# A change to a kernel

A Trainium2 kernel in raw Bass. Each change is traced through the code before it is run; then its result is given, and at the end why.

## The inputs

From the reference program:

~~~python
D_MODEL = 1024
BATCH = 1
SEQ = 512
DEPTH = 1
D_MIX = D_MODEL
D_A = D_MIX // 2
D_B = D_MIX - D_A
CHUNK = 128
H_A = 4
HD_A = D_A // H_A
H_B = 4
HD_B = D_B // H_B
CONV_W = 31
D_FF = 4 * D_MODEL
IN_COLS = 2 * D_A + 2 * D_B
EPS = 1e-6
HEAD_DIM = 64
DSA_HEADS = 8
DIFF_HEADS = 4
DIFF_DIM = 64
IDX_HEADS = 8
IDX_DIM = 64
TOPK_MAX = 256
D_FF_2 = 4 * D_MODEL
ROPE_THETA = 10000.0
Q_BLOCK = 128
NEG = -1e30
DSA_W = DSA_HEADS * HEAD_DIM
DIFF_W = DIFF_HEADS * 2 * DIFF_DIM
MIX_W = DSA_W + DIFF_W
IN_SIZES = (DSA_W, DSA_W, DSA_W,
            IDX_HEADS * IDX_DIM, IDX_DIM, IDX_HEADS,
            DIFF_W, DIFF_W, DIFF_W)
IN_COLS_2 = int(sum(IN_SIZES))
SPLIT_POINTS = tuple(int(v) for v in np.cumsum(IN_SIZES)[:-1])
f32 = jnp.float32
_drawn_inputs = setup_inputs
def setup_inputs(seed=0):
    out = dict(first_inputs(seed))
    for name, value in second_inputs(seed + 1).items():
        if name != "x":
            out[name + "_2"] = value
    return out
def setup_inputs(seed=0):
    import zlib
    import numpy as np
    out = dict(_drawn_inputs(seed))
    spreads = {}
    factors = {'sgu_ln_g': 9.54,
     'sgu_ln_b': 23.607,
     'conv_ln_b': 3.391,
     'g_post_mix_2': 3.989,
     'g_pre_mlp_2': 12.617,
     'g_post_mlp_2': 45.136,
     'g_diff_sub_2': 12.129,
     'lambda_q1_2': 43.528,
     'lambda_k1_2': 200.0,
     'lambda_q2_2': 2.781,
     'sgu_b': 3.059}
    for name, (base, spread) in spreads.items():
        noise = np.random.default_rng([zlib.crc32(name.encode()), seed]).standard_normal(out[name].shape)
        drawn = base * np.exp(spread * noise) if base else spread * noise
        out[name] = __import__('jax').numpy.asarray(drawn.astype(out[name].dtype))
    for name, factor in factors.items():
        out[name] = (out[name] * factor).astype(out[name].dtype)
    return out
~~~

## The kernel

This version passes the check below. Parts that the changes do not touch are left out, as marked.

~~~python
from contextlib import ExitStack
import math
import numpy as np
import concourse.bass as bass
from concourse import mybir
F32 = mybir.dt.float32
F32R = mybir.dt.float32r
ALU = mybir.AluOpType
ACT = mybir.ActivationFunctionType
P = 128
D = 1024
S = 512
KT = D // P
TB = S // P
FF = 4 * D
FT = FF // P
FH = FT // 2
TAPS = 31
# ... lines 19 to 23 left out
HD = 64
TOPK = 128
DIFF_HEADS = 4
EPS = 1e-6
NEG = -1e30
TAKEN = -3e38
LAM_INIT = 0.8 - 0.6 * math.exp(0.0)
# ... lines 31 to 37 stand in the diff
PLAIN = 8
C_GLU = 0
C_V = C_GLU + 8
C_U = C_V + 4
C_OUT1 = C_U + 4
C_FF1 = C_OUT1 + 8
C_IDXK = C_FF1 + 4 * FH
# ... lines 45 to 51 left out
C_FF2 = C_OUT2 + 8
CHUNKS = C_FF2 + 4 * FH
# ... lines 54 to 89 left out
LATER = slice(P, S)
# ... lines 91 to 130 left out
def build(nc, a):
    ctx = ExitStack()
    with ctx:
# ... lines 134 to 142 left out
        def sem(name):
            return ctx.enter_context(nc.semaphore(name))
        x = sb("x", [P, KT, S])
        xh_at = place[0]
        xh = sb("xh", [P, KT, S], F32R)
        xl_at = place[0]
        xl = sb("xl", [P, KT, S], F32R)
        raw = [sb(f"raw{i}", [P, 1024]) for i in range(SLOTS)]
        wh_at = place[0]
        wh = [sb(f"wh{i}", [P, 1024], F32R) for i in range(SLOTS)]
        wl_at = place[0]
        wl = [sb(f"wl{i}", [P, 1024], F32R) for i in range(SLOTS)]
# ... lines 155 to 158 left out
        ident = sb("ident", [P, P])
# ... lines 160 to 163 left out
        eps = sb("eps", [P, TB])
        cols = sb("cols", [P, NCOLS])
        rb = sb("rb", [P, S])
        ss = sb("ss", [P, S])
        sq = [sb(f"sq{i}", [P, S]) for i in range(2)]
        sd = sb("sd", [P, 8])
# ... lines 170 to 195 left out
        half = FH // 2 * S * 4
# ... lines 197 to 215 left out
        ym = at("ym", [P, KT, S], F32, uh_at + 8192)
# ... lines 217 to 243 left out
        bank = [ctx.enter_context(nc.psum_tensor(f"bank{i}", [P, S], F32)) for i in range(8)]
        NB = bank[7]
# ... lines 246 to 255 left out
        x4_bank = [bank[4], bank[5], bank[6]]
# ... lines 257 to 261 left out
        high_ready, split_ready, chunk_done = sem("high_ready"), sem("split_ready"), sem("chunk_done")
# ... lines 263 to 265 left out
        sums_done, totals_ready, sd_ready, rn_ready, bc_done, bc_used = (
            sem("sums_done"), sem("totals_ready"), sem("sd_ready"), sem("rn_ready"), sem("bc_done"), sem("bc_used"))
        xh_ready, xl_ready, sq_ready, sq_added = sem("xh_ready"), sem("xl_ready"), sem("sq_ready"), sem("sq_added")
        x1_ready, part_done, conv_pool = sem("x1_ready"), sem("part_done"), sem("conv_pool")
        x1_kept, tap_ready, first_even_done = sem("x1_kept"), sem("tap_ready"), sem("first_even_done")
        evacuated, down_out = sem("evacuated"), sem("down_out")
# ... lines 272 to 290 left out
        gain_ready, second_mean, lam_dots, x3_ready = (
            sem("gain_ready"), sem("second_mean"), sem("lam_dots"), sem("x3_ready"))
        tables_scaled, rope_step, rope_ready = sem("tables_scaled"), sem("rope_step"), sem("rope_ready")
        rope_moved = [sem("rope_moved_even"), sem("rope_moved_odd")]
        ki_ready, ki_moved, wi_transposed, wnat_ready = (
            sem("ki_ready"), sem("ki_moved"), sem("wi_transposed"), sem("wnat_ready"))
        logit_done, relu_out, score_step, top_step = (
            sem("logit_done"), sem("relu_out"), sem("score_step"), sem("top_step"))
        scores_done, shifted, exp_done, probs_ready, turned, pT_ready, pv_done, o_kept = (
# ... lines 300 to 307 stand in the diff
        x4_saved = [sem(f"x4_saved{i}") for i in range(4)]
        first_squares, first_bias, first_gained, last_squares, last_root, last_factor, last_gained, first_scaled = (
            sem("first_squares"), sem("first_bias"), sem("first_gained"), sem("last_squares"), sem("last_root"),
            sem("last_factor"), sem("last_gained"), sem("first_scaled"))
        result, pool_result, stored = sem("result"), sem("pool_result"), sem("stored")
        def pair_buffer(p, i):
            j = 2 * (place_in(p) % 2) + i
            return (sq[0], sq[1], ss, pair_buffer3[run_of(p)])[j][:]
# ... lines 316 to 319 left out
        def product_bank(p, i):
            return bank[(7 * place_in(p) + i + run_of(p) // 3) % 5][:, EARLY]
        def col(name, k, n=1):
            return cols[:, COLS[name] + k:COLS[name] + k + n]
        block = ctx.enter_context(nc.Block())
        @block.sync
        def _(sp):
# ... lines 327 to 335 left out
            def load_rounds(first, last):
                with sp.Fori(first, last) as i:
                    for c in range(SLOTS):
                        sp.wait_ge(split_ready, i * SLOTS + (c - SLOTS + 1))
                        sp.dma_start(raw[c][:], stream[bass.ds(i * SLOTS + c, 1), :, :].rearrange("a p n -> (a p) n")
                                     ).then_inc(raw_loaded[c], 16)
            def load(n):
                sp.wait_ge(split_ready, n - SLOTS + 1)
# ... lines 344 to 394 left out
        def _(pool):
            nc.gpsimd.memset(ident[:], 0.0).then_inc(consts_ready, 1)
# ... lines 397 to 408 left out
            nc.gpsimd.memset(eps[:], EPS).then_inc(consts_ready, 1)
            nc.gpsimd.memset(gpad[:, :, 0:PAD], 0.0).then_inc(consts_ready, 1)
            def high(c):
                nc.gpsimd.tensor_scalar(wh[c][:], raw[c][:], 1.0, 1.0, ALU.mult, ALU.mult).then_inc(high_ready, 1)
            def low(c):
                nc.gpsimd.tensor_tensor(wl[c][:], raw[c][:], wh[c][:].bitcast(F32), ALU.subtract
                                        ).then_inc(split_ready, 1)
            pool.wait_ge(half_loaded, 16)
            for i in range(4):
# ... lines 418 to 425 left out
                nc.gpsimd.tensor_tensor(wl[0][:, quarter], raw[0][:, quarter], wh[0][:, quarter].bitcast(F32),
                                        ALU.subtract).then_inc(half_split if i < 3 else split_ready, 1)
            pool.wait_ge(raw_loaded[1], 16)
            nc.gpsimd.tensor_scalar(wh[1][:, 512:], raw[1][:, 512:], 1.0, 1.0, ALU.mult, ALU.mult).then_inc(high_ready, 1)
# ... lines 430 to 477 left out
            def conv_merge(h):
# ... lines 479 to 482 left out
                else:
# ... lines 484 to 488 left out
                    nc.gpsimd.tensor_tensor(conv_p[:], conv_p[:], conv_a[:, 1], ALU.add).then_inc(conv_merged, 1)
            def x4_squares():
                done = 5 * KT
                pool.wait_ge(sq_ready, done + 2)
                nc.gpsimd.tensor_tensor(ss[:], sq[0][:], sq[1][:], ALU.add).then_inc(sq_added, 2)
                for k in range(2, KT):
                    pool.wait_ge(sq_ready, done + k + 1)
                    pool.wait_ge(sq_added, done + k)
                    nc.gpsimd.tensor_tensor(ss[:], ss[:], sq[k % 2][:], ALU.add).then_inc(sq_added, 1)
# ... lines 498 to 509 left out
            def split_pair(p):
# ... lines 511 to 519 left out
                nc.gpsimd.tensor_scalar(high_a[:], a[:], 1.0, 1.0, ALU.mult, ALU.mult).then_inc(high_ready, 1)
                pool.wait_ge(high_ready, n + 1)
                nc.gpsimd.tensor_tensor(low_a[:, 0:512], a[:, 0:512], high_a[:, 0:512].bitcast(F32), ALU.subtract)
                nc.gpsimd.tensor_tensor(low_a[:, 512:], a[:, 512:], high_a[:, 512:].bitcast(F32), ALU.subtract
                                        ).then_inc(split_ready, 1)
# ... lines 525 to 529 left out
                nc.gpsimd.tensor_tensor(low_b[:, 0:512], b[:, 512:], high_b[:, 0:512].bitcast(F32), ALU.subtract
                                        ).then_inc(split_ready, 1)
            def split_pairs(run):
                for p in pairs_of(run):
                    split_pair(p)
                n0, f0 = chunk_of(p) + 2, tile_pair(p) + 2
                for c in range(SLOTS):
# ... lines 537 to 540 left out
                    else:
                        pool.wait_ge(chunk_done, n0)
# ... lines 543 to 576 left out
        def _(pe):
# ... lines 578 to 582 left out
            def chunk_transposed(s, out, mh, ml, operand=None, tiles0=0, start=True, stop=True, hooks={},
                                 tokens=slice(0, S)):
                for k in range(8):
                    if operand is not None:
                        pe.wait_ge(operand[0], operand[1] + k + 1)
                    ks = slice(k * P, k * P + P)
                    last = three(out, wh[s][:, ks], wl[s][:, ks], mh[:, tiles0 + k, tokens], ml[:, tiles0 + k, tokens],
# ... lines 590 to 593 left out
            def group_natural(n0, b0, before, between=()):
                for j in range(4):
                    s = (n0 + j) % SLOTS
                    pe.wait_ge(split_ready, n0 + j + 1)
                    for t in range(TB):
# ... lines 599 to 602 left out
                        for kk in range(2):
                            k = 2 * j + kk
                            ws = slice(kk * 512, kk * 512 + 512)
                            mm(out, xh[:, k, ts], wh[s][:, ws], start=k == 0, stop=False)
                            mm(out, xh[:, k, ts], wl[s][:, ws], start=False, stop=False)
                            last = mm(out, xl[:, k, ts], wh[s][:, ws], start=False, stop=k == 7)
                        if j == 3 and t < 3:
                            last.then_inc(natural_done, 1)
# ... lines 611 to 621 stand in the diff
                        pe.wait_ge(xh_ready, tiles0 + k + 1)
                        if n0 + c == 0 and k in (0, 2):
                            pe.wait_ge(half_split, k // 2 + 1)
                        if k == (4 if n0 + c == 0 else 0):
                            pe.wait_ge(split_ready, n0 + c + 1)
                        if k == 0 and evacuated_before is not None:
                            pe.wait_ge(evacuated, evacuated_before + c + 1)
                        mm(bank[b][:], wh[s][:, ks], xh[:, k], start=k == 0, stop=False)
                        mm(bank[b][:], wl[s][:, ks], xh[:, k], start=False, stop=False)
                    for c, b in enumerate(banks):
                        k = turn - lag * c
                        if not 0 <= k < 8:
                            continue
                        s = (n0 + c) % SLOTS
                        pe.wait_ge(xl_ready, tiles0 + k + 1)
                        last = mm(bank[b][:], wh[s][:, k * P:k * P + P], xl[:, k], start=False, stop=k == 7)
                        if k == 7:
                            last.then_inc(chunk_done, 1)
                    if between is not None:
                        between(turn)
            def norm_sums(i, src, which, ready, count, src2=None):
                if i >= 1:
                    pe.wait_ge(bc_used, i)
                pe.wait_ge(ready, count)
                for t in range(TB):
                    if i in TURNED_NORMS:
                        last = nc.tensor.transpose(NB[:, t * P:t * P + P], src[:, t * P:t * P + P], ident[:])
                    else:
                        last = mm(NB[:, t:t + 1], src[:, t * P:t * P + P], inv[:, which:which + 1],
                                  start=True, stop=True)
                if src2 is not None:
                    for t in range(TB):
                        last = mm(NB[:, 4 + t:5 + t], src2[:, t * P:t * P + P], inv[:, which:which + 1],
                                  start=True, stop=True)
                last.then_inc(sums_done, 1)
            def head_sums(h):
# ... lines 658 to 662 left out
                pe.wait_ge(head_sq, 5 + h)
                pe.wait_ge(eps_scaled, h + 1)
                mm(NB[:, at:at + TB], ident[:], scaled_eps[:, TB * h:TB * h + TB], start=True, stop=False)
                for t in range(TB):
                    last = mm(NB[:, at + t:at + t + 1], sq[h % 2][:, t * P:t * P + P], inv[:, 1:2],
                              start=False, stop=t == TB - 1)
# ... lines 669 to 679 stand in the diff
                last.then_inc(sums_done, 1)
            def spread(out, r):
                for t in range(TB):
                    last = nc.tensor.transpose(out[:, t * P:t * P + P], r[:, t:t + 1].to_broadcast([P, P]), ident[:])
                return last
            def norm_spread(i):
                pe.wait_ge(rn_ready, i + 1)
                r = rn1[:] if i == 6 else rn[:, 4:8] if i in (9, 11) else rn[:, 0:4]
                spread(NB, r).then_inc(bc_done, 1)
# ... lines 689 to 702 left out
            def mix_weight_sums():
                pe.wait_ge(sguw_masked, 1)
                pe.wait_ge(bc_used, 1)
                mm(NB[:], ones[:], sguw[:].rearrange("p a b -> p (a b)"), start=True, stop=True).then_inc(mix_sums, 1)
# ... lines 707 to 712 left out
            def first_chunk():
                for k in range(KT):
                    ks = slice(k * P, k * P + P)
                    if k == 6:
                        pe.wait_ge(split_ready, 1)
                    elif k % 2 == 0:
                        pe.wait_ge(half_split, k // 2 + 1)
                    pe.wait_ge(xh_ready, k + 1)
                    mm(bank[0][:], wh[0][:, ks], xh[:, k], start=k == 0, stop=False)
                    mm(bank[0][:], wl[0][:, ks], xh[:, k], start=False, stop=False)
                    pe.wait_ge(xl_ready, k + 1)
                    last = mm(bank[0][:], wh[0][:, ks], xl[:, k], start=False, stop=k == KT - 1)
                last.then_inc(chunk_done, 1)
            def chunk_highs_first(c, between=None):
# ... lines 727 to 738 left out
                pe.wait_ge(split_ready, c + 1)
# ... lines 740 to 748 left out
            pe.wait_ge(split_ready, 4)
            chunk_transposed(3, bank[3][:], xh, xl, hooks={1: lambda: norm_spread(0)})
            for n in range(C_GLU + 4, C_V):
                pe.wait_ge(split_ready, n + 1)
# ... lines 753 to 757 left out
            for m in range(4):
                n = C_U + m
                pe.wait_ge(split_ready, n + 1)
# ... lines 761 to 766 left out
            def out1_first(o):
                n = C_OUT1 + o // 2
                if o % 2 == 0:
                    pe.wait_ge(split_ready, n + 1)
# ... lines 771 to 784 left out
            def out1_heads(o, ks):
                for k in ks:
                    c, i = divmod(3 * o + k, 8)
                    n = C_OUT1 + 4 + c
                    pe.wait_ge(split_ready, n + 1)
# ... lines 790 to 799 left out
            def out1_last(o):
                n = C_OUT1 + 7
                if o == 0:
                    pe.wait_ge(split_ready, n + 1)
# ... lines 804 to 806 left out
                if o >= 4:
                    pe.wait_ge(xl_ready, KT + o - 3)
                ws = slice(o * P, o * P + P)
                last = three(bank[X1_BANKS[o % 4]][:], wh[n % SLOTS][:, ws], wl[n % SLOTS][:, ws], uh[:, 7], ul[:, 7],
# ... lines 811 to 828 left out
            for o in range(4):
                out1_heads(o, range(2, 3))
            norm_spread(4)
            for o in range(4, 8):
                out1_heads(o, range(3))
            for o in range(4):
# ... lines 835 to 841 stand in the diff
                    pe.wait_ge(evacuated, e0 + c - 3)
                    hooks = {0: lambda: norm_sums(i, ss, 0, sq_added, squares)} if c == 5 else {}
                    chunk_transposed((c0 + c) % SLOTS, bank[c % 4][:], xh, xl, hooks=hooks)
            def product(out, slot, part, mh, ml):
                for k in range(4):
                    ks = slice(512 * part + k * P, 512 * part + k * P + P)
                    last = three(out, wh[slot][:, ks], wl[slot][:, ks], mh(k), ml(k), k == 0, k == 3)
                return last
            def pair(p):
# ... lines 851 to 855 left out
                pe.wait_ge(split_ready, n + 1)
# ... lines 857 to 862 left out
                product(out[0], slot[0], 0, lambda k: xh[:, k, EARLY], lambda k: xl[:, k, EARLY]
# ... lines 864 to 870 left out
                product(out[1], slot[0], 1, lambda k: xh[:, 4 + k, EARLY], lambda k: xl[:, 4 + k, EARLY]
# ... lines 872 to 899 left out
                pe.wait_ge(split_ready, n + 2)
# ... lines 901 to 906 left out
            def feed_forward(h, c0):
# ... lines 908 to 914 left out
                for c in range(4):
                    o, kk = divmod(c, 2)
                    pe.wait_ge(split_ready, dn0 + c + 1)
# ... lines 918 to 922 left out
                with pe.Fori(1, 4) as r:
                    for c in range(4):
                        o, kk = divmod(c, 2)
                        pe.wait_ge(split_ready, r * 4 + (dn0 + c + 1))
# ... lines 927 to 933 left out
            def project(n, u, operand=None, hooks={}, tokens=slice(0, S)):
                pe.wait_ge(split_ready, n + 1)
# ... lines 936 to 959 left out
            project(C_QI, 1, hooks={0: lambda: norm_sums(6, ss, 0, sq_added, 4 * KT, src2=ss2), 6: lambda: norm_spread(6)},
                    tokens=LATER)
# ... lines 962 to 1067 left out
            def step(n):
# ... lines 1069 to 1083 left out
                if n in SPREAD_AT and SPREAD_AT[n] == 3:
                    pe.wait_ge(xl_ready, 3 * KT + 3)
# ... lines 1086 to 1094 left out
            def out2(m, ks):
                n = C_OUT2 + 4 + m
                pe.wait_ge(split_ready, n + 1)
                if m == 0 and ks[0] == 0:
                    pe.wait_ge(xl_ready, 3 * KT + 4 + 3)
# ... lines 1100 to 1118 left out
            def rows_group(n0, h, d):
# ... lines 1120 to 1122 left out
                for j in range(tail):
                    n = n0 + j
                    s = n % SLOTS
                    pe.wait_ge(split_ready, n + 1)
# ... lines 1127 to 1149 left out
                for t in range(TB):
                    ts = slice(t * P, t * P + P)
                    for j in range(tail, 8):
                        s = (n0 + j) % SLOTS
                        pe.wait_ge(split_ready, n0 + j + 1)
                        for kk in range(2):
                            f = 2 * j + kk
                            ws = slice(kk * 512, kk * 512 + 512)
                            mm(bank[t][:], uh[:, f, ts], wh[s][:, ws], start=False, stop=False)
                            mm(bank[t][:], uh[:, f, ts], wl[s][:, ws], start=False, stop=False)
                            last = mm(bank[t][:], ul[:, f, ts], wh[s][:, ws], start=False, stop=f == 15)
                    if tail < 8:
                        last.then_inc(rows_done, 1)
            for h in range(2):
                if h == 0:
                    feed_first(C_FF2, E_FF2, 4 * KT, 13, 6 * KT)
                for p in pairs_of(2 + h):
                    pair(p)
                for d in range(2):
                    rows_group(C_FF2 + 2 * FH * h + FH + 8 * d, h, d)
        @block.scalar
        def _(act):
# ... lines 1172 to 1175 left out
            A(soft[:, 0:1], eps[:, 0:1], ACT.Sqrt).then_inc(table_loaded, 1)
            def norm_sd(i):
                if i in TURNED_NORMS:
                    act.wait_ge(totals_ready, TURNED_NORMS.index(i) + 1)
                    A(sd[:, 0:TB], totals[:], ACT.Sqrt, scale=1.0 / D, bias=eps[:, 0:1]).then_inc(sd_ready, 1)
                    return
                act.wait_ge(sums_done, i + 1)
# ... lines 1183 to 1189 stand in the diff
            squares = [0]
            def square(src, scale=1.0):
                i = squares[0]
                if i >= 2:
                    act.wait_ge(sq_added, i - 1)
                A(sq[i % 2][:], src, ACT.Square, scale=scale).then_inc(sq_ready, 1)
# ... lines 1196 to 1198 left out
            for k in range(KT):
                act.wait_ge(x_loaded[k], 16)
                A(xh[:, k], x[:, k], ACT.Copy, scale=col("norm1", k)).then_inc(xh_ready, 1)
                if k == 3:
                    act.wait_ge(raw_loaded[0], 16)
                    A(wh[0][:, 512:], raw[0][:, 512:], ACT.Copy).then_inc(high_ready, 1)
            act.wait_ge(raw_loaded[1], 16)
            A(wh[1][:, 0:512], raw[1][:, 0:512], ACT.Copy).then_inc(scalar_high, 1)
# ... lines 1207 to 1219 left out
            def head_in(h):
# ... lines 1221 to 1225 left out
                A(cm[:, h % 2], bank[4][:], ACT.Copy).then_inc(cm_ready, 1)
            def head_out(h):
# ... lines 1228 to 1236 left out
                A(uh[:, 4 + h], out[:], ACT.Copy).then_inc(mixb_high, 1)
# ... lines 1238 to 1240 left out
            def v_gelu(t):
# ... lines 1242 to 1245 left out
                A(vg[:, t], bank[t][:], ACT.Gelu, scale=rn1[:, t:t + 1]).then_inc(evacuated, 1)
            def a_high(h):
                act.wait_ge(mix_used, h + 1)
                A(uh[:, h], bank[h][:], ACT.Copy).then_inc(mixa_high, 1)
            def conv_start(j):
                act.wait_ge(glu_ready, j + 1)
                for t in (first_tap[j], first_tap[j] + 1):
                    acc, before = chain_of[j, t], [t0 for t0 in (TAPS - 2, TAPS - 1) if chain_of[j - 1, t0] == chain_of[j, t]]
                    act.wait_ge(conv_step, turn_of[j - 1, before[0]] + 1)
                    src, w = gpad[:, j, t:t + S], col("conv_w", j * TAPS + t)
                    if t == first_tap[j]:
                        A(conv_acc[acc][:], src, ACT.Identity, scale=w, bias=col("conv_b", j)).then_inc(conv_started, 1)
                    else:
                        A(conv_acc[acc][:], src, ACT.Copy, scale=w).then_inc(conv_started, 1)
            def tap(t):
# ... lines 1261 to 1265 left out
                A(out[:], gpad[:, 3, t:t + S], ACT.Copy, scale=col("conv_w", 3 * TAPS + t)).then_inc(tap_ready, 1)
# ... lines 1267 to 1277 left out
            A(mvs[:, :, 2:3], mvs[:, :, 1:2], ACT.Sqrt, bias=eps[:, 0:1]).then_inc(v_std, 1)
            act.wait_ge(v_factor, 1)
            for t in range(TB):
                A(vg[:, t], vg[:, t], ACT.Identity, scale=mvs[:, t, 3:4], bias=mvs[:, t, 4:5]).then_inc(v_normed, 1)
# ... lines 1282 to 1302 left out
            A(soft[:, 0:1], eps[:, 0:1], ACT.Sqrt).then_inc(table_loaded, 1)
# ... lines 1304 to 1306 left out
            A(soft[:, 0:1], eps[:, 0:1], ACT.Sqrt).then_inc(table_loaded, 1)
# ... lines 1308 to 1424 left out
            A(wnat[:, 1:].rearrange("p a b -> p (a b)"), bank[6][:, 32:P], ACT.Copy).then_inc(wnat_ready, 1)
# ... lines 1426 to 1436 left out
            def natural(dst, n0, before):
                for t in range(TB):
                    if t < 3:
                        act.wait_ge(natural_done, before + t + 1)
                    else:
                        act.wait_ge(chunk_done, n0 + 4)
                    A(dst[:, t], bank[(1 + t) % 4][:], ACT.Copy, scale=rn1[:, t:t + 1]).then_inc(evacuated, 1)
# ... lines 1444 to 1464 left out
            def keep_turned(n):
# ... lines 1466 to 1473 left out
                for e in turns_of(n):
                    act.wait_ge(turned, turns_to(n - 1) + e + 1)
                    A(pT[n % 2][e][:, 0:N], bank[turn_bank[e]][:, 0:N], ACT.Copy).then_inc(pT_ready, 1)
            def keep_output(h):
# ... lines 1478 to 1483 left out
                A(kept[h][:], bank[1 if h == 3 else 6][:], ACT.Copy).then_inc(o_kept, 1)
                act.wait_ge(o_kept, h + 1)
                A(sq[h % 2][:], kept[h][:], ACT.Square).then_inc(head_sq, 1)
            def head_roots(n):
                act.wait_ge(sums_done, n // 8 * 2 + 7)
                A(sd[:, 0:8], NB[:, 0:8], ACT.Sqrt).then_inc(sd_ready, 1)
            def step(n):
                if 0 <= n < TILES:
                    keep_turned(n)
                if n in HIGH_AT:
# ... lines 1494 to 1496 left out
                    A(xh[:, 4 + h], kept[h][:] if h < 2 else NB[:], ACT.Copy).then_inc(xh_ready, 1)
# ... lines 1498 to 1502 left out
                for piece in pieces_at(n):
                    o, k = divmod(piece, 4)
                    if k == 3:
# ... lines 1506 to 1509 left out
                        A(ym[:, o], bank[(2, 7)[o % 2]][:], ACT.Copy).then_inc(evacuated, 1)
# ... lines 1511 to 1514 left out
                if n > DIFF_TILES + TB and n % TB == 1 or n == TILES:
                    pair = (n - DIFF_TILES - 1) // TB - (n != TILES)
                    act.wait_ge(pv_done, DIFF_TILES + TB * (pair + 1))
                    A(xh[:, pair], bank[(6, 1)[pair % 2]][:], ACT.Copy).then_inc(xh_ready, 1)
            for n in range(-2, TILES + 1):
                step(n)
            A(soft[:, 0:1], eps[:, 0:1], ACT.Sqrt).then_inc(table_loaded, 1)
            for k in range(KT):
                act.wait_ge(evacuated, E_OUT2 + 8 + k + 1)
                if k == 0:
                    act.wait_ge(sums_done, 11)
                square(ym[:, k])
                if k == KT - 1:
                    norm_sd_last(12)
                A(ym[:, k], ym[:, k], ACT.Copy, scale=col("post_mix", k)).then_inc(ym_gained, 1)
            def keep_x4(k):
# ... lines 1531 to 1538 stand in the diff
                    square(x[:, k - 1])
            keep_x4(KT - 1)
            act.wait_ge(x4_kept, KT)
            square(x[:, KT - 1])
            act.wait_ge(xl_ready, 5 * KT)
            scaled_parts(4, "pre_mlp")
            plain_tiles(C_FF2, 2 * FH, 13, 4, pairs_of(2)[0], "pre_mlp")
# ... lines 1546 to 1554 left out
            act.wait_ge(chunk_done, C_FF2 + 2 * FH)
            pair_tiles(3)
            act.wait_ge(chunk_done, C_FF2 + 3 * FH)
# ... lines 1558 to 1563 left out
            for t in range(TB):
                act.wait_ge(down_out, 16 + 2 * TB + t + 1)
                A(tmp[t][:], y0[:, t], ACT.Square, scale=row_scale[:, t:t + 1], accum_out=row_squares[:, t:t + 1]).then_inc(first_squares, 1)
            def last_rows(t):
                act.wait_ge(last_added, t + 1)
                A(tmb[t][:], y1[:, t], ACT.Square, scale=row_scale[:, t:t + 1],
# ... lines 1570 to 1572 left out
                A(sd[:, t:t + 1], row_squares[:, 4 + t:5 + t], ACT.Sqrt, scale=row_weight_mean[:, t:t + 1],
                  bias=row_bias[:, t:t + 1]
                  ).then_inc(last_root, 1)
            def first_rows(t):
                act.wait_ge(last_factor, t + 1)
                act.wait_ge(first_gained, t + 1)
                A(y0[:, t], y0[:, t], ACT.Copy, scale=row_factor[:, t:t + 1]).then_inc(first_scaled, 1)
# ... lines 1580 to 1584 left out
        def _(dve):
# ... lines 1586 to 1591 left out
            def mul(out, p, q):
                return V.tensor_tensor(out, p, q, ALU.mult)
            squares = [0]
            lows = [0]
            def add_square(acc, first, out=None):
# ... lines 1597 to 1600 left out
                else:
                    dve.wait_ge(sq_added, i)
                    V.tensor_tensor((acc if out is None else out)[:], acc[:], sq[i % 2][:], ALU.add).then_inc(sq_added, 1)
                squares[0] += 1
            def low_part(k, src, gain):
                dve.wait_ge(xh_ready, lows[0] + 1)
                V.scalar_tensor_tensor(out=xl[:, k], in0=src, scalar=gain, in1=xh[:, k].bitcast(F32),
                                       op0=ALU.mult, op1=ALU.subtract).then_inc(xl_ready, 1)
                lows[0] += 1
            def low_of(k, src):
                dve.wait_ge(xh_ready, lows[0] + 1)
                V.tensor_tensor(xl[:, k], src, xh[:, k].bitcast(F32), ALU.subtract).then_inc(xl_ready, 1)
# ... lines 1613 to 1623 left out
            def norm_factor(i, keep=None):
                dve.wait_ge(sd_ready, i + 1 if i < 8 else i - 1)
                if i:
                    dve.wait_ge(bc_done, i)
                V.reciprocal(rn[:, 0:TB], sd[:, 0:TB]).then_inc(rn_ready, 1)
# ... lines 1629 to 1636 left out
            for k in range(KT):
                dve.wait_ge(sq_ready, k + 1)
                if k == 0:
                    V.tensor_copy(ss[:], sq_bank[0][:]).then_inc(sq_added, 1)
                else:
                    dve.wait_ge(sq_added, k)
                    V.tensor_tensor(ss[:], sq_bank[k % 2][:], ss[:], ALU.add).then_inc(sq_added, 1)
# ... lines 1644 to 1648 left out
            def value(j):
                dve.wait_ge(chunk_done, C_GLU + 2 * j + 1)
                mul(gpad[:, j, PAD:], bank[(2 * j) % 4][:], rb[:]).then_inc(evacuated, 1)
            def gate(j):
                dve.wait_ge(chunk_done, C_GLU + 2 * j + 2)
                mul(tmp[j][:], bank[(2 * j + 1) % 4][:], rb[:]).then_inc(evacuated, 1)
            def glu(j):
                dve.wait_ge(sig_ready, j + 1)
                mul(gpad[:, j, PAD:], gpad[:, j, PAD:], tmb[j][:]).then_inc(glu_ready, 1)
            steps = [0]
            def conv(taps):
                for i in range(steps[0], steps[0] + taps):
# ... lines 1661 to 1663 left out
                    src, w = gpad[:, j, t:t + S], col("conv_w", j * TAPS + t)
# ... lines 1665 to 2144 left out
            def shift(n):
# ... lines 2146 to 2150 left out
                for e in range(2):
                    slot = 2 * (n % 3) + e
                    dve.wait_ge(scores_done, 2 * (n + (tb == 0)) + e + 1)
                    V.tensor_tensor_reduce(out=probs[slot][:, 0:N], in0=bank[4 + e][:, score_columns(n)], in1=m,
                                           scale=-ATT_SCALE, scalar=3e38, op0=ALU.add, op1=ALU.min,
                                           accum_out=soft[:, slot:slot + 1]).then_inc(shifted, 1)
            def normalise(n):
# ... lines 2158 to 2164 left out
                if diff:
# ... lines 2166 to 2169 left out
                    V.scalar_tensor_tensor(out=p, in0=probs[slot + 1][:, 0:N], scalar=soft[:, f + 1:f + 2],
                                           in1=p, op0=ALU.mult, op1=ALU.add).then_inc(probs_ready, 1)
                    if tb == TB - 1:
                        totals = sums0[:, n - 3:n + 1]
                        V.scalar_tensor_tensor(out=scaled_eps[:, n - 3:n + 1], in0=totals, scalar=EPS, in1=totals,
                                               op0=ALU.mult, op1=ALU.mult).then_inc(eps_scaled, 1)
                else:
                    for e in range(2):
# ... lines 2178 to 2180 left out
                        V.tensor_scalar(p, p, soft[:, f + e:f + e + 1], None, ALU.mult).then_inc(probs_ready, 1)
            def head_factors(b):
                dve.wait_ge(sd_ready, 9 + b)
                dve.wait_ge(bc_done, 8 + 2 * b)
                V.reciprocal(rn[:, 0:8], sd[:, 0:8]).then_inc(rn_ready, 2)
            def step(n):
                if 0 <= n < TILES:
                    normalise(n)
                if n in LOW_AT:
                    h = LOW_AT[n]
                    if h == 2:
                        dve.wait_ge(xl_ready, 3 * KT + 2)
                        lows[0] += 2
                    dve.wait_ge(xh_ready, lows[0] + 1)
                    V.tensor_tensor(xl[:, 4 + h], NB[:], xh[:, 4 + h].bitcast(F32), ALU.subtract).then_inc(xl_ready, 1)
# ... lines 2196 to 2212 left out
                if n in SPREAD_AT:
                    h = SPREAD_AT[n]
                    dve.wait_ge(bc_done, 9 + h)
                    V.scalar_tensor_tensor(out=kept[h][:] if h < 2 else NB[:], in0=kept[h][:], scalar=diff_gain[:],
                                           in1=NB[:], op0=ALU.mult, op1=ALU.mult).then_inc(bc_used, 1)
# ... lines 2218 to 2244 left out
            for k in range(KT):
# ... lines 2246 to 2248 left out
                    dve.wait_ge(even_out_done, 4 + k // 2 + 1)
                V.tensor_tensor(ym[:, k], bank[OUT2_BANKS[k % 4]][:], ym[:, k], ALU.add).then_inc(evacuated, 1)
                if 0 < k < KT - 1:
                    add_square(bank[4], k == 1)
                if k == KT - 2:
                    add_square(bank[4], False, ss)
# ... lines 2255 to 2263 stand in the diff
                mul(x4_bank[k % 3][:], ym[:, k], NB[:]).then_inc(y_scaled if k < KT - 1 else bc_used, 1)
            def x4_sum(k):
# ... lines 2266 to 2286 stand in the diff
            link(mul(row_scale[:], rn[:, 0:TB], rn[:, 0:TB]))
            link(mul(row_weight[:], row_scale[:], row_scale[:]))
            link(V.reciprocal(row_weight[:], row_weight[:]))
            V.tensor_scalar(row_weight_mean[:], row_weight[:], 1.0 / D, None, ALU.mult).then_inc(row_scaled, 1)
            pair_run(2)
            def rows_out(n0, done0, i):
                if i < 3:
                    dve.wait_ge(rows_done, done0 + i + 1)
                else:
                    dve.wait_ge(chunk_done, n0 + 8)
# ... lines 2297 to 2302 left out
            for t in range(TB):
                rows_out(C_FF2 + FH, 0, t)
# ... lines 2305 to 2313 left out
            for i, t in enumerate(ROW_ORDER[1]):
                rows_out(C_FF2 + FH + 8, 3, i)
# ... lines 2316 to 2319 left out
            for t in range(TB):
                rows_out(C_FF2 + 3 * FH, 6, t)
                dve.wait_ge(down_out, 16 + TB + t + 1)
                V.tensor_tensor(y0[:, t], bank[4 + t][:], y0[:, t], ALU.add).then_inc(down_out, 1)
# ... lines 2324 to 2326 left out
            mul(row_bias[:], row_bias[:], row_weight[:]).then_inc(first_bias, 1)
            for t in range(TB):
                mul(y0[:, t], y0[:, t], post[:, 0:512]).then_inc(first_gained, 1)
            dve.wait_ge(x4_moved, 16 * TB)
            for t in range(TB):
                dve.wait_ge(rows_done, 9 + t + 1)
                V.tensor_tensor(y1[:, t], bank[t][:], y1[:, t], ALU.add).then_inc(last_added, 1)
                dve.wait_ge(last_added, t + 1)
                mul(bank[t][:], y1[:, t], post[:, 512:]).then_inc(last_gained, 1)
                dve.wait_ge(last_root, t + 1)
                V.reciprocal(row_factor[:, t:t + 1], sd[:, t:t + 1]).then_inc(last_factor, 1)
                dve.wait_ge(last_gained, t + 1)
                dve.wait_ge(last_factor, t + 1)
                V.scalar_tensor_tensor(out=x4rows[:, t, 512:], in0=bank[t][:], scalar=row_factor[:, t:t + 1],
                                       in1=x4rows[:, t, 512:], op0=ALU.mult, op1=ALU.add).then_inc(result, 1)
            V.scalar_tensor_tensor(out=x4rows[:, 3, 0:512], in0=y0[:, 3], scalar=row_factor[:, 3:4],
                                   in1=x4rows[:, 3, 0:512], op0=ALU.mult, op1=ALU.add).then_inc(result, 1)
# ... lines 2344 to 2406 left out
~~~

## The check

Each version is built for the chip and then run in the instruction-level simulator with its race detector on. The run must end, and the outputs must be finite and agree with the reference within bounds. A version can fail by a data race, a semaphore race, a deadlock, NaN or inf, wrong values, a read of memory that it has not written, or a refusal by the build. The simulator fills memory that was never written with NaN and refuses most reads of bytes that still belong to an earlier tile.

## Change 1, to the kernel above

~~~diff
--- before.py
+++ after.py
@@ -31,7 +31,7 @@
 IDX_SCALE = (8 ** -0.5) * (64 ** -0.5)
 ATT_SCALE = 64 ** -0.5
 SLOTS = 4
-WARM_MIDDLE = 3
+WARM_MIDDLE = 2
 Q = S // 2
 EARLY = slice(0, Q)
 LATE = slice(Q, S)
@@ -300,8 +300,8 @@
             sem("scores_done"), sem("shifted"), sem("exp_done"), sem("probs_ready"), sem("turned"),
             sem("pT_ready"), sem("pv_done"), sem("o_kept"))
         lam_exp, eps_scaled = sem("lam_exp"), sem("eps_scaled")
-        ym_gained, y_scaled, x4_ready, x4_kept = (
-            sem("ym_gained"), sem("y_scaled"), sem("x4_ready"), sem("x4_kept"))
+        ym_gained, y_scaled, x4_ready, x4_kept, x4_begun, x4_half_high = (
+            sem("ym_gained"), sem("y_scaled"), sem("x4_ready"), sem("x4_kept"), sem("x4_begun"), sem("x4_half_high"))
         post_loaded, x4_turned, x4_moved, rows_done, last_added = (
             sem("post_loaded"), sem("x4_turned"), sem("x4_moved"), sem("rows_done"),
             sem("last_added"))
@@ -611,11 +611,24 @@
                     last.then_inc(chunk_done, 1)
                     for stage in between[j:j + 1]:
                         stage()
-            def several(n0, banks, tiles0, between=None, evacuated_before=None, lag=0):
+            def high_halves(n0, banks, tiles0, evacuated_before):
+                for tokens in (EARLY, LATE):
+                    if tokens is EARLY:
+                        pe.wait_ge(x4_half_high, 1)
+                    else:
+                        pe.wait_ge(xh_ready, tiles0 + 1)
+                    for c, b in enumerate(banks):
+                        s = (n0 + c) % SLOTS
+                        if tokens is EARLY:
+                            pe.wait_ge(split_ready, n0 + c + 1)
+                            pe.wait_ge(evacuated, evacuated_before + c + 1)
+                        mm(bank[b][:, tokens], wh[s][:, 0:P], xh[:, 0, tokens], start=tokens is EARLY, stop=False)
+                        mm(bank[b][:, tokens], wl[s][:, 0:P], xh[:, 0, tokens], start=False, stop=False)
+            def several(n0, banks, tiles0, between=None, evacuated_before=None, lag=0, begun=0):
                 for turn in range(8 + lag * (len(banks) - 1)):
                     for c, b in enumerate(banks):
                         k = turn - lag * c
-                        if not 0 <= k < 8:
+                        if not begun <= k < 8:
                             continue
                         s = (n0 + c) % SLOTS
                         ks = slice(k * P, k * P + P)
@@ -669,11 +682,10 @@
                 last.then_inc(sums_done, 1)
             def norm_sums_last(i, count):
                 pe.wait_ge(bc_used, i)
-                mm(NB[:], ident[:], eps[:, 0:1].to_broadcast([P, S]), start=True, stop=False)
                 mean = inv[:, 0:1].to_broadcast([P, P])
                 pe.wait_ge(sq_added, count - 1)
                 for t in range(TB):
-                    mm(NB[:, t * P:t * P + P], ss[:, t * P:t * P + P], mean, start=False, stop=False)
+                    mm(NB[:, t * P:t * P + P], ss[:, t * P:t * P + P], mean, start=t == 0, stop=False)
                 pe.wait_ge(sq_ready, count)
                 for t in range(TB):
                     last = mm(NB[:, t * P:t * P + P], sq[1][:, t * P:t * P + P], mean, start=False, stop=t == TB - 1)
@@ -835,7 +847,9 @@
                 out1_last(o)
             def feed_first(c0, e0, xl0, i, squares, between=None):
                 together = 3
-                several(c0, range(together), xl0, between, evacuated_before=e0 - 4)
+                if c0 == C_FF2:
+                    high_halves(c0, range(together), xl0, e0 - 4)
+                several(c0, range(together), xl0, between, evacuated_before=e0 - 4, begun=c0 == C_FF2)
                 pe.wait_ge(xl_ready, xl0 + KT)
                 for c in range(together, PLAIN):
                     pe.wait_ge(split_ready, c0 + c + 1)
@@ -1183,7 +1197,8 @@
                 A(sd[:, 0:TB], NB[:, 0:TB], ACT.Sqrt, bias=eps[:, 0:1]).then_inc(sd_ready, 1)
             def norm_sd_last(i):
                 act.wait_ge(sums_done, i)
-                A(sd[:, 0:TB], NB[:].rearrange("p (a b) -> p a b", a=TB)[:, :, 0], ACT.Sqrt).then_inc(sd_ready, 1)
+                A(sd[:, 0:TB], NB[:].rearrange("p (a b) -> p a b", a=TB)[:, :, 0], ACT.Sqrt,
+                  bias=eps[:, 0:1]).then_inc(sd_ready, 1)
             def norm_rb(i, out):
                 act.wait_ge(bc_done, i + 1)
                 A(out[:], NB[:], ACT.Copy).then_inc(bc_used, 1)
@@ -1531,8 +1546,14 @@
                 act.wait_ge(xl_ready, 4 * KT + k + 1)
                 A(x[:, k], x4_bank[k % 3][:], ACT.Copy).then_inc(x4_kept, 1)
             for k in range(KT):
-                act.wait_ge(x4_ready, k + 1)
-                A(xh[:, k], x4_bank[k % 3][:], ACT.Copy, scale=col("pre_mlp", k)).then_inc(xh_ready, 1)
+                if k == 0:
+                    act.wait_ge(x4_begun, 1)
+                    A(xh[:, 0, EARLY], x4_bank[0][:, EARLY], ACT.Copy, scale=col("pre_mlp", 0)).then_inc(x4_half_high, 1)
+                    act.wait_ge(x4_ready, 1)
+                    A(xh[:, 0, LATE], x4_bank[0][:, LATE], ACT.Copy, scale=col("pre_mlp", 0)).then_inc(xh_ready, 1)
+                else:
+                    act.wait_ge(x4_ready, k + 1)
+                    A(xh[:, k], x4_bank[k % 3][:], ACT.Copy, scale=col("pre_mlp", k)).then_inc(xh_ready, 1)
                 if k:
                     keep_x4(k - 1)
                     act.wait_ge(x4_kept, k)
@@ -2255,9 +2276,18 @@
             norm_factor(12)
             dve.sem_inc(sq_added, 1)
             squares[0] += 1
+            def x4_first():
+                out = x4_bank[0]
+                dve.wait_ge(bc_done, 13)
+                dve.wait_ge(ym_gained, 1)
+                for half in (EARLY, LATE):
+                    mul(out[:, half], ym[:, 0, half], NB[:, half]).then_inc(y_scaled, 1)
+                dve.wait_ge(x3_ready, 1)
+                dve.wait_ge(y_scaled, 1)
+                V.tensor_tensor(out[:, EARLY], out[:, EARLY], x[:, 0, EARLY], ALU.add).then_inc(x4_begun, 1)
+                dve.wait_ge(y_scaled, 2)
+                V.tensor_tensor(out[:, LATE], out[:, LATE], x[:, 0, LATE], ALU.add).then_inc(x4_ready, 1)
             def x4_scale(k):
-                if k == 0:
-                    dve.wait_ge(bc_done, 13)
                 if k >= 3:
                     dve.wait_ge(x4_kept, k - 2)
                 dve.wait_ge(ym_gained, k + 1)
@@ -2266,21 +2296,25 @@
                 dve.wait_ge(x3_ready, k + 1)
                 out = x4_bank[k % 3][:]
                 if k < KT - 1:
-                    dve.wait_ge(y_scaled, k + 1)
+                    dve.wait_ge(y_scaled, k + 2)
                 else:
                     dve.wait_ge(bc_used, 13)
                 V.tensor_tensor(out, out, x[:, k], ALU.add).then_inc(x4_ready, 1)
             def x4_low(k):
+                if k == 0:
+                    dve.wait_ge(x4_half_high, 1)
                 low_part(k, x4_bank[k % 3][:], col("pre_mlp", k))
-            x4_scale(0)
-            x4_sum(0)
+            x4_first()
             x4_scale(1)
-            for k in range(KT):
-                x4_low(k)
+            x4_low(0)
+            x4_sum(1)
+            x4_scale(2)
+            for k in range(1, KT):
                 if k < KT - 1:
                     x4_sum(k + 1)
                 if k < KT - 2:
                     x4_scale(k + 2)
+                x4_low(k)
             squares[0] += KT
             plain_run(C_FF2, 13, 4, pairs_of(2)[0], "pre_mlp")
             dve.wait_ge(rn_ready, 14)
~~~

### Trace

1. The hunks, in order.
- `WARM_MIDDLE` goes from 3 to 2; its users are left out.
- Two new semaphores, `x4_begun` and `x4_half_high`.
- PE: new `high_halves` does the k=0 high matmuls of banks 0..2 in halves `EARLY` = columns 0:256 and `LATE` = 256:512; `several` gains `begun`.
- PE `norm_sums_last`: the eps matmul into `NB` goes; `start=t == 0` moves to the `ss` matmuls.
- PE `feed_first`: for `C_FF2` it calls `high_halves`, then `several` with `begun=True`.
- ACT `norm_sd_last`: adds `bias=eps[:, 0:1]`.
- ACT x4 loop: k=0 copies `x4_bank[0]` (bank 4) into `xh[:, 0]` in two halves.
- DVE: `x4_first` replaces `x4_scale(0)` and `x4_sum(0)`; the `y_scaled` wait becomes `k + 2`; `x4_low(0)` waits on `x4_half_high`; the loop is reordered.

2. Do the `NB` sums survive the loss of the eps matmul? The Trainium skill, page PSUM — Partial Sum Buffer, states that a first matmul clears the written-bits of the whole bank on the quadrants it writes, and that a later matmul overwrites where the bit is clear. The output has 128 partitions, so all four quadrants are cleared. t=0 writes columns 0:128 with start. t=1, 2, 3 find clear bits in 128:256, 256:384 and 384:512 and overwrite. The four `sq[1]` matmuls then add. All 512 columns are written before ACT reads columns 0, 128, 256 and 384. The Sqrt now computes sqrt(mean + 1e-6) through the bias. `eps` is written by the pool memset at the start and is first read by ACT long before. `pe.wait_ge(bc_used, i)` stays ahead of the first write to `NB`. The sums are right.

3. Does `high_halves` accumulate correctly? EARLY, bank b: the `wh` matmul starts the bank and writes 0:256, then `wl` adds. LATE: `start=False` on 256:512 finds clear bits, overwrites, and `wl` adds. No other start hits banks 0..2 in between, since each c has its own bank. In `several`, `begun=True` compares as 1, so the first inner loop skips k=0, and the only `start=k == 0` is skipped with it. The second inner loop keeps `if not 0 <= k < 8`, so the `xl[:, 0]` matmul still runs after `xl_ready >= 33`. The values are the same as before.

4. Which waits left with the skipped k=0 trip? `xh_ready >= 33`, `split_ready >= n0+c+1` and `evacuated >= evacuated_before+c+1`. `high_halves` repeats the last two on the EARLY pass. It waits `x4_half_high >= 1` before reading `xh[:, 0, EARLY]` and `xh_ready >= 33` before LATE. ACT increments `xh_ready` once for k=0, on the LATE copy, so the count of 32+1 is unchanged. The `half_split` wait applies only when `n0 + c == 0`, which `C_FF2` is not.

5. DVE counts. `y_scaled`: the two muls of `x4_first` give 1 and 2. `x4_scale(1)` gives 3, and `x4_sum(1)` waits 1+2 = 3. `x4_scale(6)` gives 8, and `x4_sum(6)` waits 8. k=7 increments `bc_used`, as before. `x4_ready`: the LATE add gives 1, `x4_sum(1)` gives 2, and ACT trip k waits k+1. Each scale and sum for k=1..7 runs once: scale 1, 2, then k+2 for k=1..5; sum 1, then k+1 for k=1..6. The counts agree.

6. Can the reordered loop lock up? The DVE order is `x4_first`, scale(1), low(0), sum(1), scale(2), then for k=1: sum(2), scale(3), low(1). scale(3) waits `x4_kept >= 1`. `keep_x4(0)` waits `xl_ready >= 33`, given by low(0), which is already issued, and ACT reaches it after trip 1, which needs sum(1). Middle trip k=3: scale(5) waits `x4_kept >= 3`, and `keep_x4(2)` needs `xl_ready >= 35` from low(2), issued in trip 2, and `x4_ready >= 4` from sum(3), also trip 2. Trip k=5: scale(7) waits `x4_kept >= 5`, and `keep_x4(4)` needs low(4) from trip 4 and sum(5) from trip 4. Trip 7 is low(7) alone. Each `xl_ready` and `x4_ready` wait named here is fed by an earlier DVE instruction, so these make no cycle.

7. Does the reorder put two engines on one bank in trips 1..7? ACT's copy k reads bank 4+k%3 between sum(k) and low(k). DVE in that window runs sum(k+1) and scale(k+2), on the other two banks. scale(k+2) reuses the bank of k-1 only after `x4_kept >= k`. low(k) waits `xh_ready`, and `keep_x4(k)` waits `xl_ready`. The three banks are held apart by those waits.

8. Are ACT and DVE kept apart on bank 4 at k=0? The DVE lines are
`V.tensor_tensor(out[:, EARLY], out[:, EARLY], x[:, 0, EARLY], ALU.add).then_inc(x4_begun, 1)`, then `dve.wait_ge(y_scaled, 2)`, then `V.tensor_tensor(out[:, LATE], out[:, LATE], x[:, 0, LATE], ALU.add).then_inc(x4_ready, 1)`.
ACT does `act.wait_ge(x4_begun, 1)` and then reads `x4_bank[0][:, EARLY]`.
The only condition on that read is completion of the EARLY add. The only condition on the LATE add is `y_scaled >= 2`, which DVE's own second mul supplies. DVE first waits on `x4_half_high` in `x4_low(0)`, after the LATE add and scale(1). ACT first waits on `x4_ready` after its EARLY copy. So no semaphore orders ACT's read of bank 4 columns 0:256 against DVE's read and write of bank 4 columns 256:512.

9. Do disjoint columns save it? `x4_bank[0]` is `bank[4]`, shape [128, 512] fp32, 2048 bytes a partition, one whole bank. EARLY is bytes 0..1023 and LATE is bytes 1024..2047, both on all 128 partitions, so every quadrant is shared. The Trainium skill, page PSUM — Partial Sum Buffer, states that two different engines on one bank and quadrant collide even at disjoint columns, ScalarE read against VectorE read or write included, and that PSUM must be guarded by bank and quadrant, not by address. The timing makes overlap natural: the EARLY add's completion releases ACT just as the LATE add is next on DVE. This is an unordered pair of accesses to one bank.

10. The remaining places. ACT's LATE copy follows `x4_ready >= 1`, and low(0) follows both `x4_half_high` and `xh_ready >= 33`, so those bank 4 accesses are ordered. The muls of `x4_first` read one PSUM input, `NB`, after `bc_done >= 13`, and write fp32, which is legal. PE's halves touch only banks 0..2. The lines that use `WARM_MIDDLE` are left out, and nothing is concluded from them.

11. Weighing. The written-bit changes, the semaphore counts and the loop order all close. One fault stands: ACT's EARLY copy out of bank 4 and DVE's LATE add into bank 4 lack an ordering on every schedule. It is met at the first x4 tile, before any value reaches the output. The bytes are disjoint, so some doubt remains whether the detector judges by bank, but the check names bank conflicts among data races. The expected failure is a PSUM bank conflict on bank 4.

Verdict before the run: it fails with a data race (chance of passing: 14 in 100).

### Result

The version failed with a data race.

~~~text
PsumBankConflict: PSUM bank conflict (core 0): Activation READ(bank4) and the earlier DVE WRITE(bank4) both use PSUM bank 4, partitions 0-31, and nothing orders them: the earlier instruction is DVE instruction #1012 and engine Activation is only synchronized with DVE instructions through #1011.
Prior Instruction I-12282 : DVE TensorTensor wait:S[y_scaled]>=2 out=[dt.float32@bank4_set+256:[[512, 128], [1, 256]]] in=[dt.float32@bank4_set+256:[[512, 128], [1, 256]], dt.float32@x_49_set+256:[[4096, 128], [1, 256]]] op=AluOpType.add  update:S[x4_ready]++1
Current Instruction I-9565 : ACT Activation wait:S[x4_begun]>=1 out=[dt.float32r@xh_50_set:[[4096, 128], [1, 256]]] in=[dt.float32@bank4_set:[[512, 128], [1, 256]], 0, dt.float32@cols_72_set+40:[[193, 128], [1, 1]], 0] func=ActivationFunctionType.Copy  update:S[x4_half_high]++1
~~~

## Trying a fix

Steps 8 and 9 found this fault. DVE #1012, the LATE add at bank4+256 waiting only on y_scaled>=2, is unordered against Activation I-9565, the EARLY copy released by x4_begun from #1011. The add must also await x4_half_high.

~~~diff
--- before.py
+++ after.py
@@ -2287,4 +2287,5 @@
                 V.tensor_tensor(out[:, EARLY], out[:, EARLY], x[:, 0, EARLY], ALU.add).then_inc(x4_begun, 1)
                 dve.wait_ge(y_scaled, 2)
+                dve.wait_ge(x4_half_high, 1)
                 V.tensor_tensor(out[:, LATE], out[:, LATE], x[:, 0, LATE], ALU.add).then_inc(x4_ready, 1)
             def x4_scale(k):
~~~

The LATE add now starts after ACT's EARLY copy, and the LATE copy already follows x4_ready, so bank 4 changes hands in turn. No cycle arises: the EARLY copy needs only x4_begun, which DVE gives before the new wait. No count changes, and PE can still begin on EARLY. The remaining risk is a second fault that the first one hid, likely in lines left out such as the users of WARM_MIDDLE; that risk weighs little. Chance of passing: 87 in 100.

The patched version passed the check.

The run confirms that nothing but the missing order between the EARLY copy and the LATE add stopped this version. It was not run on a chip. The patch cures the fault: `dve.wait_ge(x4_half_high, 1)` now stands before the LATE add. It gives up the overlap of that copy with that add, which one bank does not allow, and also with the DVE instructions behind that add, such as `x4_scale(1)`, since DVE runs them in order. The same wait in `x4_low(0)` is now redundant. No run tested the other hunks alone.

## Why change 1 failed

The Trainium skill, page PSUM — Partial Sum Buffer, gives the deciding rule: two engines on one bank and quadrant collide even at disjoint columns. It reports error status 1004 and wrong reads when such accesses overlap, so this version could give wrong values on a chip too (not run).

Before the change, ACT waited on `x4_ready` from a single whole-bank add, and DVE returned to bank 4 in `low_part` only after `xh_ready`.

The trace in hindsight. The forecast before the first run was right: step 8 found the unordered pair, and step 9 applied the bank and quadrant rule. One statement is false: step 11 says that the check names bank conflicts among data races, but the text of the check does not mention bank conflicts. Step 7's window is incomplete: between sum(k) and low(k) DVE also runs scale(k+1) and, from k=2, low(k-1), both off bank 4+k%3, so its conclusion holds. The result settles the doubt of step 11: the detector judges by bank. The counts of 33 in steps 3, 4, 6 and 10 rested on earlier increments in left-out lines. The patched version keeps the code of step 2, `high_halves` and the reordered loop as changed, so its pass supports those closings, in the simulator only.

To carry over. When a PSUM tile is split by columns so that a second engine can start on the first half, check whether both halves lie in one bank and share a 32-partition quadrant. If they do, the second engine's early access must wait for the first engine's access to the later half as well, or that access must wait for the early one, or the later half must go to another bank.
